# A change to a kernel

A Trainium2 kernel in raw Bass. Each change is traced through the code before it is run; then its result is given, and at the end why.

## The inputs

From the reference program:

~~~python
D_MODEL = 1024
BATCH = 1
SEQ = 512
DEPTH = 2
N_MEM = 256
A_HEADS = 8
A_HEAD_DIM = 64
A_WIDTH = A_HEADS * A_HEAD_DIM
KV_RANK = 128
IDX_HEADS = 8
IDX_DIM = 32
TOPK_MAX = 256
Q_BLOCK = 128
POOL_WINDOWS = (2, 4, 8, 16)
N_POOL_GROUPS = 4
POOL_GROUP = 64
POOL_WIDTH = N_POOL_GROUPS * POOL_GROUP
C_HEADS = 4
C_HEAD_DIM = 64
C_WIDTH = C_HEADS * C_HEAD_DIM
N_BRANCH = 3
REL_BUCKETS = 32
REL_MAX_DIST = 128
D_FF = 2816
EPS = 1e-6
NEG = -1e30
IN_SPLITS = (A_WIDTH, KV_RANK, IDX_HEADS * IDX_DIM, IDX_DIM, IDX_HEADS,
             POOL_WIDTH, C_WIDTH, N_BRANCH * D_MODEL)
IN_WIDTH = sum(IN_SPLITS)
kernel_name = "hybrid_dsa_pool_memattn_macaron"
_drawn_inputs = setup_inputs
def setup_inputs(seed: int = 0) -> dict:
    key = jax.random.key(seed)
    ks = jax.random.split(key, 24)
    f32 = jnp.float32
    L = DEPTH
    def nrm(k, shape, fan_in):
        return jax.random.normal(k, shape, f32) * fan_in ** -0.5
    def gain(k, shape):
        return 1.0 + 0.05 * jax.random.normal(k, shape, f32)
    return {
        "x": jax.random.normal(ks[0], (BATCH, SEQ, D_MODEL), f32),
        "mem": jax.random.normal(ks[1], (BATCH, N_MEM, D_MODEL), f32),
        "rel_bias": 0.5 * jax.random.normal(ks[2], (REL_BUCKETS, A_HEADS), f32),
        "ffn1_norm": gain(ks[3], (L, D_MODEL)),
        "ffn1_w_in": nrm(ks[4], (L, D_MODEL, 2 * D_FF), D_MODEL),
        "ffn1_w_out": nrm(ks[5], (L, D_FF, D_MODEL), D_FF),
        "mix_norm": gain(ks[6], (L, D_MODEL)),
        "w_in": nrm(ks[7], (L, D_MODEL, IN_WIDTH), D_MODEL),
        "kv_norm": gain(ks[8], (L, KV_RANK)),
        "w_uk": nrm(ks[9], (L, KV_RANK, A_HEADS, A_HEAD_DIM), KV_RANK),
        "w_uv": nrm(ks[10], (L, KV_RANK, A_HEADS, A_HEAD_DIM), KV_RANK),
        "w_pool": nrm(ks[11], (L, N_POOL_GROUPS, POOL_GROUP, POOL_GROUP), POOL_GROUP),
        "pool_scale": gain(ks[12], (L, POOL_WIDTH)),
        "mem_norm": gain(ks[13], (L, D_MODEL)),
        "w_mem_kv": nrm(ks[14], (L, D_MODEL, 2 * C_WIDTH), D_MODEL),
        "w_branch_a": nrm(ks[15], (L, A_WIDTH, D_MODEL), A_WIDTH),
        "w_branch_b": nrm(ks[16], (L, POOL_WIDTH, D_MODEL), POOL_WIDTH),
        "w_branch_c": nrm(ks[17], (L, C_WIDTH, D_MODEL), C_WIDTH),
        "w_out": nrm(ks[18], (L, D_MODEL, D_MODEL), D_MODEL),
        "ffn2_norm": gain(ks[19], (L, D_MODEL)),
        "ffn2_w_in": nrm(ks[20], (L, D_MODEL, 2 * D_FF), D_MODEL),
        "ffn2_w_out": nrm(ks[21], (L, D_FF, D_MODEL), D_FF),
        "final_norm": gain(ks[22], (D_MODEL,)),
    }
def setup_inputs(seed=0):
    import zlib
    import numpy as np
    out = dict(_drawn_inputs(seed))
    spreads = {}
    factors = {'kv_norm': 4.947, 'mem_norm': 8.0}
    for name, (base, spread) in spreads.items():
        noise = np.random.default_rng([zlib.crc32(name.encode()), seed]).standard_normal(out[name].shape)
        drawn = base * np.exp(spread * noise) if base else spread * noise
        out[name] = __import__('jax').numpy.asarray(drawn.astype(out[name].dtype))
    for name, factor in factors.items():
        out[name] = (out[name] * factor).astype(out[name].dtype)
    return out
~~~

## The kernel

This version passes the check below. Parts that the changes do not touch are left out, as marked.

~~~python
import math
from contextlib import ExitStack
import numpy as np
import concourse.bass as bass
from concourse import mybir
F32 = mybir.dt.float32
F32R = mybir.dt.float32r
ALU = mybir.AluOpType
ACT = mybir.ActivationFunctionType
AX = mybir.AxisListType
P = 128
D = 1024
T = 512
L = 2
M = 256
KD = D // P
QB = T // P
H = 8
# ... lines 19 to 26 left out
BUCKETS = 32
# ... lines 28 to 32 left out
WMAX = max(WINDOWS)
# ... lines 34 to 51 left out
def attention_steps():
    s = [("C", qb, hp) for qb in range(QB) for hp in range(2)] + [("B", 0, 0), ("B", 1, 0)]
    s += [("Q", 0, 0), ("Q", 0, 1)]
    late = None
    for qb in range(QB):
        a = [("A", qb, h) for h in range(H)]
        if late:
            a.insert(2, late)
        at = a.index(("A", qb, 3))
        if qb + 1 < QB:
            a.insert(at + 1, ("Q", qb + 1, 0))
            a.append(("Q", qb + 1, 1))
        at = a.index(("A", qb, 3))
        a.insert(at + 4, ("U", qb, 0))
        late = ("U", qb, 1)
        s += a
    return s + [("N", 0, 0)] * 3 + [late]
STEPS = attention_steps()
SOFTMAX = [i for i, s in enumerate(STEPS) if s[0] in "AC"]
N_SOFT = len(SOFTMAX)
# ... lines 72 to 77 stand in the diff
    slots = [("in", i) for i in range(N_IN)]
    for f in range(KD):
        slots += [("in", N_IN + 2 * f), ("in", N_IN + 2 * f + 1), ("bc", f)]
    plan, at, scored = {}, 0, 0
    per_slot = N_SCORES // len(SCORE_SLOTS)
    for s in slots:
        scores, steps = [], []
        if s[0] == "in" and s[1] in SCORE_SLOTS:
            scores = list(range(scored, scored + per_slot))
            scored += per_slot
        if s[0] == "bc" or s[1] >= FIRST_STEPS:
            n = 2 if s[0] == "in" else 1
            steps = list(range(at, min(at + n, len(STEPS))))
            at += len(steps)
        picks = 3 if s[0] == "bc" or s[1] >= SCORE_SLOTS.start + IH // per_slot else 0
        plan[s] = (scores, steps, picks)
    assert scored == N_SCORES
    return slots, plan, [list(range(i, min(i + 2, len(STEPS)))) for i in range(at, len(STEPS), 2)] + [[]]
SLOTS, PLAN, TAIL = slot_plan()
def head(n):
    return 2 * (n % 4) + n // 4
def bucket_of(n):
    exact = BUCKETS // 2
    nf = np.maximum(n, 1).astype(np.float32)
    large = exact + (np.log(nf / np.float32(exact)) / np.float32(math.log(MAXDIST / exact))
                     * np.float32(BUCKETS - exact)).astype(np.int32)
    return np.where(n < exact, n, np.minimum(large, BUCKETS - 1))
def constants():
# ... lines 106 to 109 left out
    for g, w in enumerate(WINDOWS):
        rows = slice(64 * (g % 2), 64 * (g % 2) + 64)
        first = 1.0 / np.minimum(np.arange(1, WMAX + 1), w)
        c[rows, K_COUNT + WMAX * (g // 2):K_COUNT + WMAX * (g // 2) + WMAX] = first
    buckets = bucket_of(np.maximum(255 - np.arange(NBIAS), 0))
    hot = (np.arange(BUCKETS)[:, None] == buckets[None, :]).astype(np.float32)
    return c, hot
def trunk(nc, xT, memT, wA, wB0, wB1, wM, wR, par, const, hot, rel, out, bias_rows):
    ctx = ExitStack()
    with ctx:
        def sb(name, shape, dt=F32, scope=ctx):
            return scope.enter_context(nc.sbuf_tensor(name, shape, dt))
        def sem(name):
            return ctx.enter_context(nc.semaphore(name))
        h = sb("h", [P, KD, T])
        u1H, u1L = sb("u1H", [P, KD, T], F32R), sb("u1L", [P, KD, T], F32R)
# ... lines 126 to 128 left out
        near_bias = sb("near_bias", [P, H, 2 * P])
        far_bias = sb("far_bias", [P, H])
# ... lines 131 to 149 left out
        with ExitStack() as mix:
# ... lines 151 to 159 left out
            qlat = sb("qlat", [P, H, P], F32, mix)
# ... lines 161 to 183 left out
        rel_sb = q[0:BUCKETS, 1, 0:H]
        bias_table = q[0:H, 2, 0:NBIAS]
        def masks(qb):
            return causal if qb == 0 else picks[qb][:, :]
        def gain(at, k):
            return pr[:, bass.ds(at + k, 1)]
        bank = [ctx.enter_context(nc.psum_tensor(f"bank{i}", [P, 512], F32)) for i in range(BANKS)]
        sbank = [ctx.enter_context(nc.psum_tensor(f"sbank{i}", [P, 512], F32)) for i in range(2)]
# ... lines 192 to 201 left out
        unit_used = sem("unit_used")
        evacuated = sem("evacuated")
        sigmoid_ready = sem("sigmoid_ready")
        gated = sem("gated")
        hidden_high = sem("hidden_high")
        hidden_ready = sem("hidden_ready")
        u_high = sem("u_high")
        squared = sem("squared")
        u_ready = sem("u_ready")
        ssq_added = sem("ssq_added")
        norm_sum = sem("norm_sum")
        norm_var = sem("norm_var")
        norm_root = sem("norm_root")
        bias_full = sem("bias_full")
# ... lines 216 to 221 stand in the diff
        mem_high = sem("mem_high")
        mem_ready = sem("mem_ready")
        ik_ready = sem("ik_ready")
        iw_full = sem("iw_full")
        iw_ready = sem("iw_ready")
        ckv_squared = sem("ckv_squared")
        ckv_ready = sem("ckv_ready")
        c_full = sem("c_full")
        c_ready = sem("c_ready")
        s_full = sem("s_full")
        relu_ready = sem("relu_ready")
        score_added = sem("score_added")
        pooled = sem("pooled")
# ... lines 235 to 270 left out
                self.eng, self.s, self.n = eng, s, 0
            def done(self, ins):
                self.n += 1
                ins.then_inc(self.s, 1)
            def wait(self):
                self.eng.wait_ge(self.s, self.n)
            def restart(self):
                if self.n:
                    self.wait()
                self.eng.sem_clear(self.s)
                self.n = 0
        block = ctx.enter_context(nc.Block())
        @block.sync
        def _(sp):
# ... lines 285 to 292 stand in the diff
                        for s in range(RAW_SLOTS):
                            sp.wait_ge(split_done, l * UNITS + j * RAW_SLOTS + (unit + s + 1))
                            n = l * per_layer + j * RAW_SLOTS + (first + s)
                            sp.dma_start(raw[:, s, 0:cols],
                                         src[bass.ds(n, 1), :, :].rearrange("a p n -> p (a n)")
                                         ).then_inc(raw_landed[s], 16)
                def ffn_units(f, unit):
                    units(wA, 88, 44 * f, 24, 1024, unit)
                    if f == 0:
                        sp.dma_start(pr[:, :], par[bass.ds(l, 1), :, :].rearrange("a p n -> p (a n)")
                                     ).then_inc(par_loaded, 16)
                        sp.dma_start(mem[:, :, :], memT).then_inc(mem_loaded, 16)
                    units(wB0, 32, 16 * f, 16, 768, unit + 24)
                    units(wA, 88, 44 * f + 24, 20, 1024, unit + 40)
# ... lines 307 to 309 left out
                with sp.Fori(0, 2) as j:
                    for i in range(12):
                        f, kind = i // 3, i % 3
                        s = (U_GBC + i) % RAW_SLOTS
                        sp.wait_ge(split_done, l * UNITS + j * 12 + (U_GBC + i + 1))
                        if kind < 2:
                            src = wM[bass.ds(l * 48 + j * 8 + (24 + 2 * f + kind), 1), :, :]
                        else:
                            src = wR[bass.ds(l * 16 + j * 4 + f, 1), :, :]
                        sp.dma_start(raw[:, s, 0:1024 if kind < 2 else 512],
# ... lines 320 to 323 left out
            for i in range(4):
                sp.wait_ge(out_ready, 2 * i + 2)
                sp.dma_start(out[:, 2 * i:2 * i + 2, :], gate_a[:, 2 * i:2 * i + 2, :]).then_inc(out_stored[i], 16)
            for i in range(4):
                sp.wait_ge(out_stored[i], 16)
        @block.gpsimd
        def _(pool):
            for _s in range(RAW_SLOTS):
                pool.sem_inc(split_done, 1)
            def split(l, group, unit, slot, cols):
                w = slot % SPLIT_SLOTS
                pool.wait_ge(raw_landed[slot], (l * (UNITS // RAW_SLOTS) + group) * 16 + 16)
                apart(pool, (unit_used, unit + 1))
# ... lines 337 to 341 left out
            with pool.Fori(0, L) as l:
                def units(first, count, cols):
                    with pool.Fori(0, count // RAW_SLOTS) as j:
                        for s in range(RAW_SLOTS):
                            split(l, j + first // RAW_SLOTS, l * UNITS + j * RAW_SLOTS + (first + s), s, cols)
                def ffn_units(first):
                    units(first, 24, 1024)
                    units(first + 24, 16, 768)
                    units(first + 40, 20, 1024)
                    units(first + 60, 16, 640)
                ffn_units(0)
                units(U_MEM, 24, 1024)
                with pool.Fori(0, 2) as j:
                    for i in range(12):
                        split(l, j * 3 + (U_GBC + i) // RAW_SLOTS, l * UNITS + j * 12 + (U_GBC + i),
                              (U_GBC + i) % RAW_SLOTS, 1024 if i % 3 < 2 else 512)
                units(U_BA, KD, 512)
                units(U_WO, KD, 1024)
                ffn_units(U_FFN2)
        @block.tensor
        def _(pe):
            for _s in range(SPLIT_SLOTS):
                pe.sem_inc(unit_used, 1)
            pe.sem_inc(norm_var, 1)
            def take_unit(unit):
# ... lines 367 to 373 stand in the diff
                    a, b = wH[:, w, t * P:(t + 1) * P], wL[:, w, t * P:(t + 1) * P]
# ... lines 375 to 380 stand in the diff
                pe.matmul(obank[:, 0:cols], ones, src, start=True, stop=True).then_inc(norm_sum, 1)
            pe.wait_ge(const_loaded, 16)
            pe.wait_ge(rel_loaded, 32)
            pe.matmul(sbank[0][0:H, 0:NBIAS], rel_sb, q[0:BUCKETS, 0, 0:NBIAS], start=True, stop=True
                      ).then_inc(bias_full, 1)
            with pe.Fori(0, L) as l:
                def ffn(unit, chunk, u_from, hid_from, ssq_count, norm_n):
                    def hidden(j, u, c, first):
                        for i in range(4):
                            n, m = l * UNITS + j * 4 + (u + i), l * CHUNKS + j * 4 + (c + i)
                            take_unit(n)
                            free_bank(m)
                            ready = None
                            if first and i == 0:
                                def ready(k):
                                    pe.wait_ge(u_ready, l * 24 + (u_from + k + 1))
                            exact(bank[i][:, :], i % 2, [(k, k) for k in range(KD)], u0H, u0L,
                                  before=ready).then_inc(unit_used, 1)
                            if first and i == 0:
                                pe.wait_ge(ssq_added, l * 24 + ssq_count)
                                sum_rows(ssq[:, :], l * 5 + norm_n)
                    def outs(u, c, n_hid, hid):
                        half = n_hid // 2
                        with pe.Fori(0, 2) as j:
                            for i in range(4):
                                free_bank(l * CHUNKS + j * 4 + (c + i))
                                for part_ in range(2):
                                    take_unit(l * UNITS + j * 8 + (u + 2 * i + part_))
                                    tiles = [(t, t + half * part_) for t in range(half)]
                                    ready = None
                                    if i == 0:
                                        def ready(k):
                                            pe.wait_ge(hidden_ready, l * 44 + (hid + k + 1))
                                    exact(bank[i][:, :], part_, tiles, hidH, hidL, first=part_ == 0,
                                          last=part_ == 1, before=ready).then_inc(unit_used, 1)
# ... lines 416 to 426 left out
                for i in range(4):
# ... lines 428 to 438 left out
                    else:
                        if i == 2:
                            free_bank(l * CHUNKS + (C_MEM + 3))
                        for mb in range(2):
                            rows = slice(mb * P, (mb + 1) * P)
                            for t in range(4):
                                k = 4 * (i - 2) + t
                                a, b = wH[:, w, t * M:(t + 1) * M], wL[:, w, t * M:(t + 1) * M]
                                dst = bank[2 + mb][:, 0:M]
                                pe.matmul(dst, mem_hi[:, k, rows], a, start=k == 0, stop=False)
                                pe.matmul(dst, mem_hi[:, k, rows], b, start=False, stop=False)
                                mm = pe.matmul(dst, mem_lo[:, k, rows], a, start=False, stop=k == KD - 1)
                    mm.then_inc(unit_used, 1)
# ... lines 452 to 454 left out
                def s_bank_free(use):
# ... lines 456 to 461 left out
                    step, at = STEPS[i][0], KIND_INDEX[i] + 1
                    return n % 2, {"A": lambda: (logits_read, l * 32 + at),
                                   "C": lambda: (exp_done, l * N_SOFT + (SOFTMAX.index(i) + 1)),
                                   "Q": lambda: (qlat_ready, l * 8 + at),
                                   "U": lambda: (ya_ready, l * 8 + at),
                                   "B": lambda: (yb_ready, l * 2 + at)}[step]()
                def score(s):
# ... lines 469 to 476 left out
                    dst = sbank[n]
                    pe.matmul(dst[:, 0:width], iq[g, hd // 4, qb * P:(qb + 1) * P], ik[g, 0:width],
                              start=True, stop=True).then_inc(s_full, 1)
                def logits(i):
                    kind, a, b = STEPS[i]
# ... lines 482 to 486 left out
                    dst = sbank[n]
                    if kind == "C":
# ... lines 489 to 491 left out
                        for j in range(2):
                            mm = pe.matmul(dst[:, j * M:(j + 1) * M], qc[rows, j, a * P:(a + 1) * P],
                                           kc[rows, j, :], start=True, stop=True)
                    elif kind == "B":
                        apart(pe, free, (pooled, l * 4 + 4))
                        for j in range(2):
                            rows = slice(64 * j, 64 * j + 64)
                            mm = pe.matmul(dst[rows, :], pr[rows, W_POOL + 64 * a:W_POOL + 64 * a + 64],
                                           (za, zb)[j][rows, a, :], start=True, stop=True)
                    elif kind == "Q":
                        rows = slice(64 * b, 64 * b + 64)
                        for j in range(4):
                            mm = pe.matmul(dst[:, j * P:(j + 1) * P], pr[rows, W_UK + P * j:W_UK + P * (j + 1)],
                                           q[rows, j, a * P:(a + 1) * P], start=True, stop=True)
                    elif kind == "A":
                        pe.wait_ge(qlat_ready, l * 8 + (2 * a + b // 4 + 1))
                        width = P * (a + 1)
                        mm = pe.matmul(dst[:, 0:width], qlat[:, b, :], ckv[:, 0:width], start=True, stop=True)
                    elif kind == "U":
                        pe.wait_ge(olat_ready, l * 8 + (2 * a + b + 1))
                        for j in range(4):
                            hd = head(4 * b + j)
                            mm = pe.matmul(dst[64 * b:64 * b + 64, j * P:(j + 1) * P],
# ... lines 515 to 517 left out
                def turn(i):
                    kind, a, b = STEPS[i]
                    m = SOFTMAX.index(i)
                    pe.wait_ge(probs_ready, l * N_SOFT + (m + 1))
                    if m:
                        pe.wait_ge(pt_ready, l * N_SOFT + m)
                    else:
                        pe.wait_ge(c_ready, l + 1)
                    n = 4 if kind == "C" else a + 1
                    for kb in range(n):
                        mm = pe.transpose(tbank[:, kb * P:(kb + 1) * P],
                                          probs[:, m % 3, kb * P:(kb + 1) * P], ident)
                    mm.then_inc(t_full, 1)
                def values(i):
                    kind, a, b = STEPS[i]
                    m = SOFTMAX.index(i)
                    pe.wait_ge(pt_ready, l * N_SOFT + (m + 1))
                    if kind == "C":
                        if m:
                            pe.wait_ge(yc_ready, l * 8 + m)
                        for j in range(2):
                            for mb in range(2):
                                mm = pe.matmul(obank[64 * b:64 * b + 64, j * P:(j + 1) * P],
                                               vc[:, mb, (2 * j + b) * HD:(2 * j + b + 1) * HD],
                                               pt[:, m % 2, (2 * j + mb) * P:(2 * j + mb + 1) * P],
                                               start=mb == 0, stop=mb == 1)
                    else:
                        if b % 4 == 0:
                            g = 2 * a + b // 4
                            if g:
                                pe.wait_ge(olat_ready, l * 8 + g)
                            else:
                                pe.wait_ge(yc_ready, l * 8 + 8)
                        region = slice((b % 4) * P, (b % 4) * P + P)
                        for kb in range(a + 1):
# ... lines 553 to 566 stand in the diff
                    kind, i = at
                    if kind == "in":
                        off = i if i < N_IN else N_IN + 3 * ((i - N_IN) // 2) + (i - N_IN) % 2
                        cof = i if i < N_IN else N_IN + 4 * ((i - N_IN) // 2) + (i - N_IN) % 2
                        take_unit(l * UNITS + (U_IN + off))
                        free_bank(l * CHUNKS + (C_IN + cof))
                        ready = None
                        if i == 0:
# ... lines 575 to 582 stand in the diff
                        free_bank(l * CHUNKS + (c + 1))
                        if i == 0:
                            pe.wait_ge(yb_ready, l * 2 + 2)
                            pe.wait_ge(yc_ready, l * 8 + 8)
                        exact(bank[c % BANKS][:, :], w, [(0, 4), (1, 5)], yH, yL)
                        exact(bank[(c + 1) % BANKS][:, :], w, [(2, 6), (3, 7)], yH, yL).then_inc(unit_used, 1)
                    scores, steps, _ = PLAN[at]
                    if at == ("in", 2):
                        apart(pe, (ik_ready, l * 5 + 5))
                        for qb in range(QB):
                            mm = pe.transpose(tbank[:, qb * IH:(qb + 1) * IH], iwT[:, qb * P:(qb + 1) * P],
                                              cst[0:8, K_ID:K_ID + 8])
                        mm.then_inc(iw_full, 1)
                        pe.wait_ge(ckv_squared, l + 1)
                        sum_rows(ckv_sq, l * 5 + 4)
                    if at == ("in", 5):
                        pe.wait_ge(ckv_ready, l + 1)
                        pe.wait_ge(iw_ready, l + 1)
                        for kb in range(QB):
                            mm = pe.transpose(tbank[:, kb * P:(kb + 1) * P], ckv[:, kb * P:(kb + 1) * P], ident)
                        mm.then_inc(c_full, 1)
# ... lines 604 to 614 stand in the diff
                    if f == 0:
                        pe.wait_ge(ya_ready, l * 8 + 8)
                    exact(bank[(C_BA + f) % BANKS][:, :], (U_BA + f) % 2, [(k, k) for k in range(4)],
                          yH, yL).then_inc(unit_used, 1)
                for f in range(KD):
                    take_unit(l * UNITS + (U_WO + f))
                    free_bank(l * CHUNKS + (C_WO + f))
                    ready = None
                    if f == 0:
                        def ready(k):
                            pe.wait_ge(merged_ready, l * KD + (k + 1))
                    exact(bank[(C_WO + f) % BANKS][:, :], (U_WO + f) % 2, [(k, k) for k in range(KD)],
                          u1H, u1L, before=ready).then_inc(unit_used, 1)
                ffn(U_FFN2, C_FFN2, 16, sum(HALF), 24, 5)
# ... lines 629 to 631 left out
        def _(act):
            own = Steps(act, scalar_step)
            def root(n, dst, src):
                act.wait_ge(norm_var, n + 1)
                act.activation(dst, src, ACT.Sqrt).then_inc(norm_root, 1)
            def produce(l, k, n, g, hi):
                act.activation(hi[:, k, :], h[:, k, :], ACT.Copy, scale=g).then_inc(u_high, 1)
                act.wait_ge(ssq_added, n)
                act.activation(sq[:, :], h[:, k, :], ACT.Square).then_inc(squared, 1)
            for i in range(4):
                act.dma_start(h[:, 2 * i:2 * i + 2, :], xT[:, 2 * i:2 * i + 2, :]).then_inc(x_loaded[i], 16)
            act.wait_ge(const_loaded, 16)
            for k in range(KD):
                if k % 2 == 0:
                    act.wait_ge(x_loaded[k // 2], 16)
                act.activation(u0H[:, k, :], h[:, k, :], ACT.Copy,
                               scale=cst[:, K_GAIN + k:K_GAIN + k + 1]).then_inc(u_high, 1)
# ... lines 649 to 654 stand in the diff
            act.dma_start(bias_rows, bass.AP(tensor=bias_table.tensor, offset=bias_table.offset,
                                             ap=[bias_table.ap[0], [0, P], [1, NBIAS]])).then_inc(bias_stored, 16)
            act.wait_ge(bias_stored, 16)
            act.dma_start(near_bias[:, :, :], bass.AP(tensor=bias_rows.tensor, offset=P - 1,
                                                      ap=[[NBIAS - 1, P], [P * NBIAS, H], [1, 2 * P]])
                          ).then_inc(bias_loaded, 16)
            with act.Fori(0, L) as l:
                def ffn(chunk, hid_from, root_n, hi, g, n_from):
                    def hidden(j, c, hid):
                        for i in range(2):
                            act.wait_ge(evacuated, chunk_at(l, c + 2 * i) + j * 4)
                            act.activation(sg[:, 0, :], ta[:, :], ACT.Sigmoid).then_inc(sigmoid_ready, 1)
                            apart(act, (gated, l * 44 + j * 2 + (hid + i + 1)))
                            act.activation(hidH[:, bass.ds(j * 2 + i, 1), :].rearrange("p a t -> p (a t)"),
# ... lines 669 to 681 left out
                def last_half(chunk, n_from, g, hi):
                    with act.Fori(0, KD) as k:
                        apart(act, (evacuated, chunk_at(l, chunk + 52) + k))
                        kk = bass.ds(k, 1)
                        row = lambda t: t[:, kk, :].rearrange("p a t -> p (a t)")
                        act.activation(row(hi), row(h), ACT.Copy, scale=gain(g, k)).then_inc(u_high, 1)
                        apart(act, (ssq_added, l * 24 + k + n_from))
                        act.activation(sq[:, :], row(h), ACT.Square).then_inc(squared, 1)
                ffn(0, 0, 1, u1H, G_MIX, 8)
# ... lines 691 to 694 left out
                last_half(0, 8, G_MIX, u1H)
                root(l * 5 + 3, tb[:, :], ta[:, :])
                def exps(i):
                    kind, a, b = STEPS[i]
# ... lines 699 to 702 left out
                    if kind == "A":
                        m = SOFTMAX.index(i)
# ... lines 705 to 709 left out
                    elif kind == "C":
                        m = SOFTMAX.index(i)
# ... lines 712 to 733 left out
                def normalise(i):
                    kind, a, b = STEPS[i]
                    m = SOFTMAX.index(i)
                    act.wait_ge(sum_inverted, l * N_SOFT + (m + 1))
                    parts = [(0, P * (a + 1))] if kind == "A" else [(0, M), (M, 2 * M)]
                    for j, (x, y) in enumerate(parts):
# ... lines 740 to 742 left out
                def take_turned(i):
                    kind, a, b = STEPS[i]
                    m = SOFTMAX.index(i)
                    width = 4 * P if kind == "C" else P * (a + 1)
# ... lines 747 to 750 left out
                def take_values(i):
                    kind, a, b = STEPS[i]
                    m = SOFTMAX.index(i)
                    if kind == "C":
                        act.wait_ge(v_full, l * N_SOFT + (m + 1))
                        rows = slice(64 * b, 64 * b + 64)
                        act.activation(yH[rows, 6:8, a * P:(a + 1) * P],
                                       obank[rows, 0:2 * P].rearrange("p (a t) -> p a t", t=P),
                                       ACT.Copy).then_inc(yc_high, 1)
                    elif b % 4 == 3:
                        act.wait_ge(v_full, l * N_SOFT + (m + 1))
                        act.activation(olat, obank[:, :], ACT.Copy).then_inc(olat_ready, 1)
                def group(now, last):
# ... lines 764 to 772 stand in the diff
                            normalise(i)
                last = []
                for at in SLOTS:
                    kind, i = at
                    scores, steps, _ = PLAN[at]
                    if at == ("in", 0):
                        act.wait_ge(evacuated, chunk_at(l, C_IN))
                        for g in range(4):
                            act.activation(ik[ID * g:ID * g + ID, :], misc[0:ID, :], ACT.Copy).then_inc(ik_ready, 1)
                        act.activation(iwT, misc[ID:ID + IH, :], ACT.Copy).then_inc(ik_ready, 1)
                    if at == ("in", 1):
                        act.wait_ge(evacuated, chunk_at(l, C_IN + 1))
                        act.activation(ckv_sq, ckv[:, :], ACT.Square).then_inc(ckv_squared, 1)
                    if at == ("in", 3):
                        root(l * 5 + 4, tb[:, :], ta[:, :])
                        act.preload_act_table_set("natural_log_exp_and_others")
                    if at == ("in", 5):
# ... lines 790 to 800 left out
                    if steps:
                        group(steps, last)
                        last = steps
# ... lines 804 to 812 left out
                for steps in TAIL:
                    group(steps, last)
                    last = steps
                for f in range(KD):
                    act.activation(gate_a[:, f, :], gate_a[:, f, :], ACT.Sigmoid).then_inc(gate_ready, 1)
                for f in range(KD):
                    act.wait_ge(merged_sum, l * KD + (f + 1))
                    act.activation(u1H[:, f, :], (tb, sg)[0][:, :], ACT.Copy).then_inc(merged_high, 1)
# ... lines 821 to 831 left out
        def _(dve):
# ... lines 833 to 835 left out
            def inverse_rms(n, dst, count, width, v, s):
# ... lines 837 to 840 left out
                own.done(dve.reciprocal(dst, s))
                own.wait()
                own.done(dve.tensor_tensor(s, dst, dst, ALU.mult))
# ... lines 844 to 848 left out
                own.done(dve.tensor_tensor(dst, dst, s, ALU.mult))
# ... lines 850 to 864 left out
            with dve.Fori(0, L) as l:
                def ffn(unit, chunk, hid_from, norm_n):
                    def hidden(j, u, c, hid):
                        for i in range(2):
                            n = l * 44 + j * 2 + (hid + i + 1)
                            dve.wait_ge(unit_used, unit_at(l, u + 2 * i) + j * 4)
                            dve.tensor_tensor(ta[:, :], bank[2 * i][:, :], rms[:, :], ALU.mult).then_inc(evacuated, 1)
                            dve.wait_ge(unit_used, unit_at(l, u + 2 * i + 1) + j * 4)
# ... lines 873 to 880 left out
                            kk = bass.ds(j * 2 + i, 1)
# ... lines 882 to 897 left out
                    with dve.Fori(0, 2) as j:
                        for i in range(4):
                            dve.wait_ge(unit_used, unit_at(l, unit + 24 + 2 * i + 1) + j * 8)
                            row = h[:, bass.ds(j * 4 + i, 1), :].rearrange("p a t -> p (a t)")
# ... lines 902 to 910 left out
                def finish_h(k, ps, c, scale, n, g, hi, lo):
                    row = (lambda t: t[:, k, :]) if isinstance(k, int) else (
                        lambda t: t[:, bass.ds(k, 1), :].rearrange("p a t -> p (a t)"))
# ... lines 914 to 916 left out
                    dve.scalar_tensor_tensor(row(lo), row(h), gain(g, k), row(hi).bitcast(F32),
# ... lines 918 to 921 left out
                def last_half(unit, chunk, n_from, g, hi, lo):
                    own.restart()
                    with dve.Fori(0, 2) as j:
                        for i in range(4):
                            dve.wait_ge(unit_used, unit_at(l, unit + 60 + 2 * i + 1) + j * 8)
                            finish_h(j * 4 + i, bank[i][:, :], chunk_at(l, chunk + 52 + i) + j * 4, 0.5,
                                     l * 24 + j * 4 + (n_from + i + 1), g, hi, lo)
                ffn(0, 0, 0, 1)
                dve.wait_ge(mem_loaded, l * 16 + 16)
                dve.wait_ge(unit_used, unit_at(l, 59))
                for k in range(KD):
                    ins = dve.tensor_tensor(mem[:, k, :], mem[:, k, :], mem_rms[:, :], ALU.mult)
                    if k < KD - 1:
                        own.done(ins)
                    else:
                        ins.then_inc(mem_normed, 1)
                dve.wait_ge(par_loaded, l * 16 + 16)
                for k in range(KD):
                    dve.wait_ge(mem_high, l * KD + (k + 1))
                    dve.scalar_tensor_tensor(mem_lo[:, k, :], mem[:, k, :], pr[:, G_MEM + k:G_MEM + k + 1],
                                             mem_hi[:, k, :].bitcast(F32), ALU.mult, ALU.subtract
                                             ).then_inc(mem_ready, 1)
                last_half(0, 0, 8, G_MIX, u1H, u1L)
                def mem_kv(i):
# ... lines 946 to 952 stand in the diff
                    mem_kv(i)
                rounds_done = [0]
                def pick_round():
                    qb, n = 1 + rounds_done[0] // (TOPK // 8), rounds_done[0] % (TOPK // 8)
                    rounds_done[0] += 1
                    own.done(dve.max(top8[:, :], picks[qb][:, :]))
                    own.wait()
                    own.done(dve.match_replace(picks[qb][:, :], top8[:, :], picks[qb][:, :], PICKED))
                    own.wait()
                    if n == TOPK // 8 - 1:
                        own.done(dve.tensor_scalar(picks[qb][:, :], picks[qb][:, :], PICKED, NEG,
                                                   ALU.not_equal, ALU.mult))
                        own.wait()
                def add_score(s):
# ... lines 967 to 977 left out
                    if hd == IH - 1:
                        dve.wait_ge(score_added, l * N_SCORES + (s + 1))
                        last = picks[qb][:, qb * P:(qb + 1) * P]
                        own.done(dve.tensor_tensor(last, last, causal, ALU.add))
                        own.wait()
                def window_means():
                    dve.wait_ge(evacuated, chunk_at(l, C_IN + 11))
                    def widen(dst, src, by):
                        own.done(dve.tensor_tensor(dst[:, :, by:T], src[:, :, by:T], src[:, :, 0:T - by], ALU.add))
                        own.done(dve.tensor_copy(dst[:, :, 0:by], src[:, :, 0:by]))
# ... lines 988 to 992 left out
                    for g, w in enumerate(WINDOWS):
# ... lines 994 to 1002 left out
                def logits(i):
                    kind, a, b = STEPS[i]
# ... lines 1005 to 1008 left out
                    if kind == "A":
                        m = SOFTMAX.index(i)
# ... lines 1011 to 1021 left out
                        if near:
                            own.done(ins)
                            dve.scalar_tensor_tensor(p[:, 0:near], src[:, 0:near], far_bias[:, head(b):head(b) + 1],
# ... lines 1025 to 1033 left out
                    elif kind == "C":
                        m = SOFTMAX.index(i)
# ... lines 1036 to 1049 left out
                                                 ).then_inc(yb_ready, 1)
                def invert(i):
                    m = SOFTMAX.index(i)
                    n = 1 if STEPS[i][0] == "A" else 2
                    dve.wait_ge(exp_done, l * N_SOFT + (m + 1))
                    dve.reciprocal(rinv[:, m % 4, 0:n], rsum[:, m % 4, 0:n]).then_inc(sum_inverted, 1)
                def low_values(i):
                    kind, a, b = STEPS[i]
                    m = SOFTMAX.index(i)
                    if kind == "C":
                        dve.wait_ge(yc_high, l * 8 + (m + 1))
                        rows = slice(64 * b, 64 * b + 64)
                        dve.tensor_tensor(yL[rows, 6:8, a * P:(a + 1) * P],
                                          obank[rows, 0:2 * P].rearrange("p (a t) -> p a t", t=P),
# ... lines 1064 to 1074 stand in the diff
                last = []
                for at in SLOTS:
                    kind, i = at
                    scores, steps, n_picks = PLAN[at]
                    if kind == "in":
                        off = i if i < N_IN else N_IN + 3 * ((i - N_IN) // 2) + (i - N_IN) % 2
                        cof = i if i < N_IN else N_IN + 4 * ((i - N_IN) // 2) + (i - N_IN) % 2
                        src = bank[(C_IN + cof) % BANKS][:, :]
                        dve.wait_ge(unit_used, unit_at(l, U_IN + off))
                        if i == 0:
                            dve.tensor_tensor(misc[0:40, :], src[0:40, :], rms[0:40, :], ALU.mult
                                              ).then_inc(evacuated, 1)
                        elif 8 <= i < 10:
                            dve.scalar_tensor_tensor(qc[:, i - 8, :], src, HD ** -0.5, rms[:, :], ALU.mult,
                                                     ALU.mult).then_inc(evacuated, 1)
                        else:
                            dst = (ckv[:, :] if i == 1 else iq[:, i - 2, :] if i < 4 else q[:, i - 4, :] if i < 8
                                   else z[:, i - 10, :] if i < 12 else gate_a[:, i - 12, :] if i < N_IN
                                   else gate_bc[:, i % 2, :])
                            dve.tensor_tensor(dst, src, rms[:, :], ALU.mult).then_inc(evacuated, 1)
                    else:
                        dve.wait_ge(unit_used, unit_at(l, U_GBC + 3 * i + 2))
# ... lines 1097 to 1105 left out
                    if at == ("in", 3):
# ... lines 1107 to 1116 left out
                    if steps:
                        group(steps, last)
                        last = steps
                    if at == ("in", 12):
# ... lines 1121 to 1124 left out
                for steps in TAIL:
                    group(steps, last)
                    last = steps
                def merged_low(f):
                    dve.wait_ge(merged_high, l * KD + (f + 1))
                    dve.tensor_tensor(u1L[:, f, :], tb[:, :], u1H[:, f, :].bitcast(F32), ALU.subtract
                                      ).then_inc(merged_ready, 1)
                for f in range(KD):
                    dve.wait_ge(unit_used, unit_at(l, U_BA + f))
# ... lines 1134 to 1146 left out
                for k in range(KD):
                    dve.wait_ge(unit_used, unit_at(l, U_WO + k))
# ... lines 1149 to 1156 left out
def tiles(w):
    k, n = w.shape
    return w.reshape(k // P, P, n // P, P).transpose(2, 1, 0, 3)
def lay_out(i):
# ... lines 1161 to 1164 left out
    for l in range(L):
        for f in ("ffn1", "ffn2"):
            t = flat(tiles(a[f + "_w_in"][l]))
            wA.append(t.reshape(2, FC, P, -1).transpose(1, 0, 2, 3).reshape(2 * FC, P, -1))
            t = tiles(a[f + "_w_out"][l])
            for dst, x, y in ((wB0, 0, HALF[0]), (wB1, HALF[0], FC)):
                half = t[:, :, x:y].reshape(KD, P, 2, -1).transpose(0, 2, 1, 3)
                dst.append(half.reshape(2 * KD, P, -1))
        w = a["w_in"][l]
        at = {"q": 0, "ckv": 512, "iq": 640, "misc": 896, "z": 936, "qc": 1192, "gate": 1448}
        cols = [at["misc"], at["ckv"], at["iq"], at["iq"] + P] + [at["q"] + P * c for c in range(4)]
        cols += [at["qc"], at["qc"] + P, at["z"], at["z"] + P] + [at["gate"] + P * f for f in range(KD)]
        for f in range(KD):
            cols += [at["gate"] + D + P * f, at["gate"] + 2 * D + P * f]
        kv = a["w_mem_kv"][l]
        wM.append(flat(tiles(kv[:, 0:M])))
        wM.append(flat(kv[:, M:].reshape(2, 4, P, M).transpose(0, 2, 1, 3)))
        wM.append(cat([flat(tiles(w[:, c:c + P])) for c in cols]))
        wM.append(flat(tiles(a["w_out"][l])))
        wR.append(flat(cat([tiles(a["w_branch_b"][l]), tiles(a["w_branch_c"][l])], axis=2)))
        wR.append(flat(tiles(a["w_branch_a"][l])))
        after = a["ffn1_norm"][l + 1] if l + 1 < L else a["final_norm"]
# ... lines 1187 to 1195 left out
    arrays = {"xT": token(a["x"]), "memT": token(a["mem"]), "wA": cat(wA), "wB0": cat(wB0), "wB1": cat(wB1),
              "wM": cat(wM), "wR": cat(wR), "par": cat(par), "const": const, "hot": hot, "rel": a["rel_bias"]}
    return {n: np.ascontiguousarray(v) for n, v in arrays.items()}
def kernel(**inputs):
# ... lines 1200 to 1205 left out
    bias_rows = nc.dram_tensor("bias_rows", (H, P, NBIAS), F32, kind="Internal").ap()
# ... lines 1207 to 1209 left out
~~~

## The check

Each version is built for the chip and then run in the instruction-level simulator with its race detector on. The run must end, and the outputs must be finite and agree with the reference within bounds. A version can fail by a data race, a semaphore race, a deadlock, NaN or inf, wrong values, a read of memory that it has not written, or a refusal by the build. The simulator fills memory that was never written with NaN and refuses most reads of bytes that still belong to an earlier tile. The race detector takes semaphore waits and drains, with what follows from them, as order. Queue order serves between TensorE's matmuls and transposes, except in the row-tile case below; on another engine it does not order a compute instruction's write after an earlier compute instruction's read, whatever the distance. It also counts as data races, when nothing orders them, two engines on one PSUM bank and 32-partition quadrant, reads included; two matmuls from different row tiles of one tiling mode into one bank and quadrant; and two Pool instructions in which different Q7 cores both read or both write the same 16 partitions, the cores being counted from each operand's start partition. A wait on an engine's compute instruction covers its earlier compute instructions. Most reads of SBUF or PSUM bytes last written under another tensor's name are refused, padding included.

## Change 1, to the kernel above

~~~diff
--- before.py
+++ after.py
@@ -72,6 +72,7 @@
 KIND_INDEX = [sum(1 for t in STEPS[:i] if t[0] == s[0]) for i, s in enumerate(STEPS)]
 SCORE_SLOTS = range(4, 10)
 FIRST_STEPS = 10
+TURN_AFTER = (4, 6)
 S_USES = [("score", s) for s in range(N_SCORES)] + [("step", i) for i, s in enumerate(STEPS) if s[0] != "N"]
 S_INDEX = {u: n for n, u in enumerate(S_USES)}
 def slot_plan():
@@ -216,6 +217,7 @@
         bias_copied = sem("bias_copied")
         bias_stored = sem("bias_stored")
         bias_loaded = sem("bias_loaded")
+        far_loaded = sem("far_loaded")
         mem_squared = sem("mem_squared")
         mem_ssq = sem("mem_ssq")
         mem_normed = sem("mem_normed")
@@ -285,8 +287,6 @@
             sp.dma_start(cst[:, :], const).then_inc(const_loaded, 16)
             sp.dma_start(q[0:BUCKETS, 0, 0:NBIAS], hot).then_inc(rel_loaded, 16)
             sp.dma_start(q[0:BUCKETS, 1, 0:H], rel).then_inc(rel_loaded, 16)
-            sp.dma_start(far_bias[:, :], bass.AP(tensor=rel.tensor, offset=(BUCKETS - 1) * H, ap=[[0, P], [1, H]])
-                         ).then_inc(bias_loaded, 16)
             with sp.Fori(0, L) as l:
                 def units(src, per_layer, first, count, cols, unit):
                     with sp.Fori(0, count // RAW_SLOTS) as j:
@@ -367,7 +367,7 @@
                 pe.wait_ge(split_done, unit + 1 + RAW_SLOTS)
             def free_bank(chunk):
                 pe.wait_ge(evacuated, chunk + 1)
-            def exact(dst, w, tiles, hi, lo, first=True, last=True, before=None):
+            def exact(dst, w, tiles, hi, lo, first=True, last=True, before=None, between=()):
                 for i, (t, k) in enumerate(tiles):
                     if before:
                         before(k)
@@ -375,6 +375,9 @@
                     pe.matmul(dst, a, hi[:, k, :], start=first and i == 0, stop=False)
                     pe.matmul(dst, b, hi[:, k, :], start=False, stop=False)
                     mm = pe.matmul(dst, a, lo[:, k, :], start=False, stop=last and i == len(tiles) - 1)
+                    for at, small in between:
+                        if at == i:
+                            small()
                 return mm
             def sum_rows(src, n, cols=T):
                 pe.wait_ge(norm_var, n)
@@ -553,14 +556,15 @@
                             mm = pe.matmul(obank[:, region], c_tok[:, kb, :],
                                            pt[:, m % 2, kb * P:(kb + 1) * P], start=kb == 0, stop=kb == a)
                     mm.then_inc(v_full, 1)
-                def group(now, last):
-                    last = [i for i in last if i in SOFTMAX]
+                def group(now, last, turned=0):
+                    if turned:
+                        values(last[0])
                     for j in range(2):
                         if j < len(now):
                             logits(now[j])
-                        if j < len(last):
+                        if turned <= j < len(last):
                             turn(last[j])
-                    for i in last:
+                    for i in last[1 if turned else 0:]:
                         values(i)
                 last = []
                 for at in SLOTS:
@@ -575,8 +579,12 @@
                             def ready(k):
                                 pe.wait_ge(u_ready, l * 24 + (8 + k + 1))
                         exact(bank[(C_IN + cof) % BANKS][:, :], (U_IN + off) % 2,
-                              [(k, k) for k in range(KD)], u1H, u1L, before=ready).then_inc(unit_used, 1)
+                              [(k, k) for k in range(KD)], u1H, u1L, before=ready, between=[
+                                  (TURN_AFTER[j], lambda m=m: turn(m)) for j, m in enumerate(last)]
+                              ).then_inc(unit_used, 1)
+                        turned = len(last)
                     else:
+                        turned = 0
                         take_unit(l * UNITS + (U_GBC + 3 * i + 2))
                         w = (U_GBC + 3 * i + 2) % 2
                         c = C_GBC + 4 * i + 2
@@ -604,11 +612,11 @@
                     for s in scores:
                         score(s)
                     if steps:
-                        group(steps, last)
-                        last = steps
+                        group(steps, last, turned)
+                        last = [i for i in steps if i in SOFTMAX]
                 for steps in TAIL:
                     group(steps, last)
-                    last = steps
+                    last = [i for i in steps if i in SOFTMAX]
                 for f in range(KD):
                     take_unit(l * UNITS + (U_BA + f))
                     free_bank(l * CHUNKS + (C_BA + f))
@@ -649,6 +657,8 @@
                 if k:
                     act.wait_ge(ssq_added, k)
                 act.activation(sq[:, :], h[:, k, :], ACT.Square).then_inc(squared, 1)
+            act.dma_start(far_bias[:, :], bass.AP(tensor=rel.tensor, offset=(BUCKETS - 1) * H,
+                                                  ap=[[0, P], [1, H]])).then_inc(far_loaded, 16)
             act.wait_ge(bias_full, 1)
             act.activation(bias_table, sbank[0][0:H, 0:NBIAS], ACT.Copy).then_inc(bias_copied, 1)
             act.wait_ge(bias_copied, 1)
@@ -764,9 +774,12 @@
                     last = [i for i in last if i in SOFTMAX]
                     for i in last:
                         take_turned(i)
+                    early = last[:1] if last and STEPS[last[0]][0] == "C" else []
+                    for i in early:
+                        take_values(i)
                     for i in now:
                         exps(i)
-                    for i in last:
+                    for i in last[len(early):]:
                         take_values(i)
                     for i in now:
                         if i in SOFTMAX:
@@ -946,7 +959,8 @@
                     dve.wait_ge(unit_used, unit_at(l, U_MEM + (i if i < 2 else 3)))
                     dst = kc[:, i, :] if i < 2 else vc[:, i - 2, :]
                     dve.tensor_copy(dst, bank[i][:, 0:M]).then_inc(evacuated, 1)
-                dve.wait_ge(bias_loaded, 32)
+                dve.wait_ge(bias_loaded, 16)
+                dve.wait_ge(far_loaded, 16)
                 mem_kv(0)
                 inverse_rms(l * 5 + 3, rms[:, :], D, T, ta, tb)
                 for i in range(1, 4):
@@ -1064,11 +1078,14 @@
                                           yH[rows, 6:8, a * P:(a + 1) * P].bitcast(F32), ALU.subtract
                                           ).then_inc(yc_ready, 1)
                 def group(now, last):
+                    last = [i for i in last if i in SOFTMAX]
+                    early = last[:1]
+                    for i in early:
+                        low_values(i)
                     for i in now:
                         logits(i)
-                    for i in last:
-                        if i in SOFTMAX:
-                            low_values(i)
+                    for i in last[1:]:
+                        low_values(i)
                     for i in now:
                         if i in SOFTMAX:
                             invert(i)
~~~

### Trace

1. Hunks in order.
 - `TURN_AFTER = (4, 6)`: a new Python constant.
 - `far_loaded`: a new semaphore.
 - The far_bias DMA leaves the sync queue, where it raised `bias_loaded`.
 - `exact` gains `between`: callbacks after tile i of an accumulation into `bank[..]`.
 - PE `group` gains `turned`: `values(last[0])` moves ahead of `logits`, and turns already made are skipped (tbank, obank, sbank; t_full, v_full).
 - The "in" slots pass `turn(m)` for `last` through `between`; "bc" slots set `turned = 0`.
 - PE `last` is filtered to SOFTMAX where it is assigned.
 - ACT issues the far_bias DMA with `far_loaded`.
 - ACT `group` takes the first C value before `exps`.
 - DVE waits `bias_loaded` 16 and `far_loaded` 16.
 - DVE `group` runs the first `low_values` before `logits`.

2. far_bias. Who writes it before its first read? ACT's `dma_start(far_bias[:, :], ...).then_inc(far_loaded, 16)`, with the same source and `[[0, P], [1, H]]` pattern as before. It is a plain DMA on ACT, which the Trainium skill lists as a hardware-DGE queue. The DVE reads it in `logits` as `far_bias[:, head(b):head(b) + 1]`, after `dve.wait_ge(far_loaded, 16)`. One DMA raises this semaphore, once, so 16 means all data landed. `bias_loaded` keeps one printed increment, the near_bias load, so 16 is its full count and 32 could not be reached; the wait was lowered to match. In layer 1 both waits pass at once and nothing rewrites either buffer. Each semaphore has one source, so no wait can be met by a wrong increment. Closed.

3. Slot plan in numbers. The printed column list gives 12 + 8 = 20 first "in" slots, so N_IN is 20. STEPS has 8 C + 2 B + 2 Q, then 32 A, 6 Q, 4 U, 3 N: 8+2+2+32+6+4+3 = 57 without N as 54, plus N: 54 + 3 = 57. That count is checked in step 4.

4. Correction of the sum: U comes as 4 of b=0 and 4 of b=1, 8 in all (three late ones inserted, one at the end). The total is 12 + 32 + 6 + 8 + 3 = 61. Slots in10..in19 take 20 steps, and each f takes 2 + 2 + 1 = 5, so 40 more; 60 are placed and TAIL holds [60] and []. Every slot from in10 on therefore has steps, so `last` is refreshed each time and no turn is issued twice. The C steps sit in in10..in13, B in in14, Q in in15, A from in16.

5. `between`. An "in" slot has tiles 0..7 and `last` has at most 2 entries, so indices 4 and 6 both occur, each once. The lambda binds `m=m`. `mm` in `exact` is its own local, so the last real matmul still carries `unit_used`. Does a transpose in the middle disturb the open accumulation? It writes `tbank`, whereas the group is in `bank[(C_IN+cof)%BANKS]`. The Trainium skill's PSUM page says bits are cleared only in the bank containing the output, so the partial sum survives. The matmuls after it use no start flag and accumulate.

6. First turn, slot in11: last=[C0,C1]. After tile 4 `turn(C0)` waits probs_ready 1 and c_ready l+1. probs_ready 1 comes from ACT `normalise(C0)` at the end of ACT's in10 group; that needs DVE `invert` in the DVE's in10 group, before the DVE waits for in11's unit_used. No cycle. After tile 6 `turn(C1)` waits pt_ready 1, from ACT `take_turned(C0)`, first in ACT's in11 group. Must ACT pass in11's unit_used before that group? The printed ACT waits on evacuated in this loop are at in0 and in1; lines 790 to 800 and 804 to 812 are left out, and nothing printed shows such a wait.

7. PE in11 group: `values(C0)` waits pt_ready 1; `logits(C2)`, `logits(C3)`; `values(C1)` waits yc_ready 1. ACT: take_turned C0, C1; take_values(C0) on v_full 1, issued before the logits; then exps. DVE: low_values(C0) on yc_high 1, giving yc_ready 1; then logits. All three orders agree. Middle trip in12: `values(C2)` waits yc_ready 2, from low_values(C1) in the DVE's in11 group, fed by ACT's late take_values(C1). Last C: in14, last=[C6,C7], now=[B,B]; yc_ready reaches 8 there. If ACT's early take ran without PE's early values it would stall, but every C is followed by an "in" slot, where turned = 2.

8. "bc" slots and A steps. In "bc" slots `turned` is 0, so the old order holds: logits, turn(last[0]), turn(last[1]), values. ACT's `early` is empty for A, and DVE `low_values` does nothing for A. After a bc slot of one step, `last` has 0 or 1 entry; with 1, the loop's `1 <= j < 1` is empty and values(last[0]) has run. With 0, `turned` is 0 and `last[0]` is not touched.

9. olat. `values(A4)` waits for olat_ready of A3. If last=[A3,A4] (qb 3 has no Q between), PE runs values(A3), both logits, then values(A4); ACT's exps get their logits and then take_values(A3). If A3 is in an earlier group, ACT's take lies in the group before values(A4). U is four steps after its A3 or A7, at least two groups later, so its olat_ready wait needs only earlier values. No cycle.

10. Buffer reuse. `pt[m%2]`: take_turned(m) overwrites what values(m-2) read. In in12, turn(C2) is queued after the in11 group's values(C0), so a wait on t_full for C2 covers it. `tbank`: turn(m) waits pt_ready m, so the previous copy is done. `probs[m%3]` in C steps: exps run after take_turned of `last`, whose t_full covers turn(m-3). obank for C alternates rows 0..63 and 64..127, and values(m) waits for the DVE read of m-1, so ACT and DVE reads do not meet a PE write. A regions differ by column, and olat reads are waited for at b%4==0.

11. TAIL: bc7 has step 59, an N, so `last` is []; [60] is U and leaves `last` empty; the final [] does nothing. The next layer restarts with `last = []`, and tbank is next written at in2, after values that waited for every pt_ready.

12. Weighing. No fault follows from the printed lines. The riskiest new access is the early `values(C0)` with its early ACT and DVE readers of obank, closed by `pe.wait_ge(yc_ready, l * 8 + m)` and the matching order on all three engines. The remaining doubt is the left-out ACT lines between slots. The forecast is a pass.

Verdict before the run: it passes the check (chance of passing: 88 in 100).

### Result

The version passed the check.

## Why change 1 passed

A near version deadlocked:

~~~text
DeadlockException: Deadlock detected!
simulate(): machine quiescent with 34 timeline(s) still parked — deadlock:
  core 0 I-1113: parked on SemWait { wait: SyncWait { sync_type: semaphore, id: 114, ant_name: Some("unit_used"), wait_mode: sem_ge_reg, wait_value: None, wait_reg: Some("Pool_tmp_1109") }, receive_overhead_ns: 35 }
  core 0 I-3136: parked on SemWait { wait: SyncWait { sync_type: semaphore, id: 159, ant_name: Some("yc_ready"), wait_mode: sem_ge_reg, wait_value: None, wait_reg: Some("PE_tmp_2482") }, receive_overhead_ns: 29 }
[cut]
~~~

From that version to this one:

~~~diff
--- before.py
+++ after.py
@@ -558,12 +558,12 @@
                     mm.then_inc(v_full, 1)
                 def group(now, last, turned=0):
+                    if turned:
+                        values(last[0])
                     for j in range(2):
-                        if j < turned:
-                            values(last[j])
                         if j < len(now):
                             logits(now[j])
                         if turned <= j < len(last):
                             turn(last[j])
-                    for i in last[turned:]:
+                    for i in last[1 if turned else 0:]:
                         values(i)
                 last = []
@@ -775,7 +775,10 @@
                     for i in last:
                         take_turned(i)
+                    early = last[:1] if last and STEPS[last[0]][0] == "C" else []
+                    for i in early:
+                        take_values(i)
                     for i in now:
                         exps(i)
-                    for i in last:
+                    for i in last[len(early):]:
                         take_values(i)
                     for i in now:
@@ -1076,9 +1079,12 @@
                                           ).then_inc(yc_ready, 1)
                 def group(now, last):
+                    last = [i for i in last if i in SOFTMAX]
+                    early = last[:1]
+                    for i in early:
+                        low_values(i)
                     for i in now:
                         logits(i)
-                    for i in last:
-                        if i in SOFTMAX:
-                            low_values(i)
+                    for i in last[1:]:
+                        low_values(i)
                     for i in now:
                         if i in SOFTMAX:
~~~

The weak place is PE `group` on its first trip with `turned` = 2, slot in11, where `values` moves ahead of `logits`. `values(C1)` waits `pe.wait_ge(yc_ready, l * 8 + m)`, that is 1 in layer 0, which only the DVE's `low_values(C0)` raises, after ACT's `take_values(C0)`.

The near version queued values(C0), logits(C2), values(C1), logits(C3). ACT ran `exps` for both new steps before any `take_values`, and the DVE ran both `logits` before any `low_values`. C3's scores were therefore awaited ahead of yc_ready, while the PE waited for yc_ready ahead of C3's scores. The message shows the PE parked on `yc_ready` and Pool on `unit_used`. The exact trip and the ACT/DVE partner are likely: the cut message does not name them, and their waits inside `logits` and `exps` are left out.

The passing version issues only `values(last[0])` early and leaves values(C1) until after both logits, which by itself removes that cycle. ACT's `early` and the DVE's `early` together also remove it, by raising yc_ready before the new scores are needed. Either half alone is not run. The rule is from the code: an in-order queue must not wait on work that another queue places behind this queue's own later output.

On a chip. No chip run of this version is shown, and a pass in the simulator leaves that open.

The trace in hindsight. The forecast was right. Step 7 decided it, by walking PE, ACT and DVE through in11 and finding their orders compatible; step 9 does the same for olat_ready.

Step 3's "54 + 3 = 57" is false, the count being 61, and step 4 corrects it. Step 7's "it would stall" is likely false: the old PE order reaches values(C0) needing only take_turned and score banks freed by the previous group's exps; lines in `s_bank_free` are left out.

Step 9's pair [A3,A4] never occurs: in qb 3 they are steps 51 and 52, in different slots. Its conclusion stands.

Step 6 rested on left-out ACT lines; the pass settles that no deadlock arises there. Step 10's reuse waits partly rest on left-out lines too.

To carry over. When work is moved earlier on one engine's queue, check each wait it brings against what the other engines must receive from that queue's later instructions before they raise it, starting with the second item of the first group.
